# A change to a kernel

A Trainium2 kernel in Tile. Each change is traced through the code before it is run; then its result is given, and at the end why.

## The inputs

From the reference program:

~~~python
D_MODEL = 1024
BATCH = 1
SEQ = 256
DEPTH = 2
HEAD_DIM = 64
ATTN_HEADS = 8
ATTN_WIDTH = ATTN_HEADS * HEAD_DIM
GLA_HEADS = 4
GLA_DK = 64
GLA_DV = 128
GLA_K_WIDTH = GLA_HEADS * GLA_DK
GLA_V_WIDTH = GLA_HEADS * GLA_DV
GLA_GATE_RANK = 16
GLA_TAU = 16.0
GLA_CHUNK = 64
MIX_WIDTH = ATTN_WIDTH + GLA_V_WIDTH
IN_WIDTH = 3 * ATTN_WIDTH + 2 * GLA_K_WIDTH + 2 * GLA_V_WIDTH + GLA_GATE_RANK
D_FF = -(-8 * D_MODEL // (3 * 256)) * 256
ROPE_THETA = 500000.0
ROPE_DIM = HEAD_DIM // 4
DILATED_PATTERNS = ((128, 1), (512, 4), (2048, 16))
N_PATTERNS = len(DILATED_PATTERNS)
N_KEYS = DILATED_PATTERNS[0][0] // DILATED_PATTERNS[0][1] + 1
Q_BLOCK = 128
RMS_EPS = 1e-6
F32 = jnp.float32
DEPTH_2 = 1
N_HEADS_FOX = 8
N_HEADS_MOBA = 8
FOX_WIDTH = N_HEADS_FOX * HEAD_DIM
MOBA_WIDTH = N_HEADS_MOBA * HEAD_DIM
MIX_WIDTH_2 = FOX_WIDTH + MOBA_WIDTH
IN_WIDTH_2 = 3 * FOX_WIDTH + 3 * MOBA_WIDTH + N_HEADS_FOX
MOBA_BLOCK = 256
MOBA_TOPK = 3
MOBA_Q_CHUNK = 64
TOP_K = 4
def setup_inputs(seed=0):
    out = dict(first_inputs(seed))
    for name, value in second_inputs(seed + 1).items():
        if name != "x":
            out[name + "_2"] = value
    return out
def setup_inputs(seed=0):
    import zlib
    import numpy as np
    out = dict(_drawn_inputs(seed))
    spreads = {}
    factors = {'b_ada_2': 4.525,
     'g_pre_mix_2': 6.004,
     'g_post_mix_2': 5.861,
     'b_forget_2': 8.0,
     'rel_bias_2': 3.91,
     'g_pre_ffn_2': 2.726,
     'g_post_ffn_2': 8.0,
     'b_router_2': 6.478,
     'b_gate_up_2': 8.0,
     'b_down_2': 52.876}
    for name, (base, spread) in spreads.items():
        noise = np.random.default_rng([zlib.crc32(name.encode()), seed]).standard_normal(out[name].shape)
        drawn = base * np.exp(spread * noise) if base else spread * noise
        out[name] = jnp.asarray(drawn.astype(out[name].dtype))
    for name, factor in factors.items():
        out[name] = (out[name] * factor).astype(out[name].dtype)
    return out
~~~

## The kernel

This version passes the check below. Parts that the changes do not touch are left out, as marked.

~~~python
import math
from contextlib import ExitStack, contextmanager
import numpy as np
import concourse.bass as bass
import concourse.tile as tile
from concourse import mybir
F32 = mybir.dt.float32
BF16 = mybir.dt.bfloat16
F32R = mybir.dt.float32r
I32 = mybir.dt.int32
U32 = mybir.dt.uint32
AF = mybir.ActivationFunctionType
ALU = mybir.AluOpType
AX = mybir.AxisListType
PSUM = bass.MemoryType.PSUM
DRAM = bass.MemoryType.DRAM
P = 128
T = 256
D = 1024
KC = D // P
DFF = 2816
NF = DFF // P
NE = 32
# ... lines 24 to 26 left out
AHEAD = 2
# ... lines 28 to 33 left out
C_IOTA = P
def constants():
    c = np.zeros((P, NCST), np.float32)
    p = np.arange(P)
    half = 8
# ... lines 39 to 44 left out
    mult = ((dist >= 0) & (dist <= 128)).astype(np.int64)
# ... lines 46 to 62 left out
        same = (u // n) == (t // n)
        right = (t % n >= n // 2)[0]
        msk[:, P + i * 64:P + (i + 1) * 64] = (same & (u % n < n // 2))[:, right]
    idio = np.zeros((P, 2 * P), np.float32)
    idio[p, p] = 1.0
# ... lines 68 to 79 left out
def kernel_body(ctx, tc, I, out, stop=None, dbg=None):
    nc = tc.nc
    V, S, G, TE = nc.vector, nc.scalar, nc.gpsimd, nc.tensor
    cpool = ctx.enter_context(tc.tile_pool(name="cpool", bufs=1))
    xpool = ctx.enter_context(tc.tile_pool(name="xpool", bufs=1))
# ... lines 85 to 91 left out
    def nm(s):
        uid[0] += 1
        return f"{s}_{uid[0]}"
    def ps():
        return psum.tile([P, 512], F32, tag="ps", name=nm("ps"))
# ... lines 97 to 102 left out
    idio = cpool.tile([P, 2 * P], F32, name="idio")
# ... lines 104 to 107 left out
    gate = cpool.tile([P, 2, NE], F32, name="gate")
    posm = cpool.tile([P, 2, NE], F32, name="posm")
# ... lines 110 to 117 left out
        G.tensor_scalar(out=r[:, :n], in0=ss, scalar1=1.0 / width, scalar2=EPS, op0=ALU.mult, op1=ALU.add)
        G.tensor_tensor(out=r[:, :n], in0=r[:, :n], in1=mhalf[:, :n], op=ALU.pow)
        return r
    def square_sum(src, dst, scale=1.0):
        S.activation(jpool.tile([P, 512], BF16, tag="junk", name=nm("junk"))[:, :src.shape[1]], src, AF.Square, scale=scale, accum_out=dst)
    def rstd_row(halves, junk=None):
# ... lines 124 to 129 left out
        G.tensor_scalar(out=r[:, :1], in0=ss[:, 0:1], scalar1=ss[:, 1:2], scalar2=EPS, op0=ALU.add, op1=ALU.add)
        G.tensor_tensor(out=r[:, :1], in0=r[:, :1], in1=mhalf[:, :1], op=ALU.pow)
        return r
    def gain(row, queue=nc.scalar):
        g = npool.tile([P, D], F32, tag="gain", name=nm("gain"), bufs=3)
        queue.dma_start(g, row.partition_broadcast(P))
        return g
    def halves(a):
        return [a[:, i * 512:(i + 1) * 512] for i in range(2)]
# ... lines 139 to 158 left out
        def h(self, kc, tok=slice(0, T)):
            return self.hi[kc // 4][:, kc % 4, tok]
        def l(self, kc, tok=slice(0, T)):
# ... lines 162 to 173 left out
    def toks(t):
        return slice(t * P, (t + 1) * P)
# ... lines 176 to 201 left out
        TE.matmul(o, lhsT=ah, rhs=bh, start=first, stop=False)
        TE.matmul(o, lhsT=al, rhs=bh, start=False, stop=False)
        TE.matmul(o, lhsT=ah, rhs=bl, start=False, stop=last)
# ... lines 205 to 220 left out
    def mm_tok(o, x, piece, k0, nk, ks, t):
        wh, wl = piece.split()
        for k in range(2):
            kc = k0 + k
            sl = slice(k * 512, (k + 1) * 512)
            mm3(o, x.h(kc, toks(t)), x.l(kc, toks(t)), wh[:, sl], wl[:, sl], kc == ks[0], kc == ks[1])
    def mm_feat(o, x, piece):
        wh, wl = piece.split()
        for kc in range(KC):
            sl = slice(kc * P, (kc + 1) * P)
            mm3(o, wh[:, sl], wl[:, sl], x.h(kc), x.l(kc), kc == 0, kc == KC - 1)
    def side(todo, n=1):
        for _ in range(n):
            if todo:
                todo.pop(0)()
    def gemm_tok(w, c0, x, todo):
        o = [ps(), ps()]
        for i, p in enumerate(load_tok(w, c0, 0) + load_tok(w, c0, 4)):
            for t in range(2):
                mm_tok(o[t], x, p, 2 * i, KC, (0, KC - 1), t)
            side(todo)
        return o
    class First:
# ... lines 244 to 261 left out
        def run(self, x, stores, late, done):
# ... lines 263 to 269 left out
            for t in range(2):
                o = [ps(), ps()]
                for b, pieces in zip(o, self.pieces):
                    for i, p in enumerate(pieces):
                        mm_tok(b, x, p, 2 * i, KC, (0, KC - 1), t)
# ... lines 275 to 281 left out
    def gemm_feat(w, c0, x, evac, todo):
        for i in range(2):
            for j, p in enumerate(load_feat(w, c0 + 256 * i)):
                o = ps()[:, :T]
# ... lines 286 to 288 left out
    class Out:
# ... lines 290 to 292 left out
        def load(self, g):
            return [(half, 4 * g + 2 * i, p) for half in range(2) for i, p in enumerate(load_tok(self.w, half * 512, 4 * g))]
        def front(self, x, todo):
            self.banks = [[ps(), ps()] for _ in range(2)]
            for half, k0, p in self.load(0):
                for t in range(2):
                    mm_tok(self.banks[t][half], x, p, k0, KC, (0, KC - 1), t)
                side(todo)
            self.back = self.load(1)
        def rear(self, x, t, ready=None):
            for i, (half, k0, p) in enumerate(self.back):
                mm_tok(self.banks[t][half], x, p, k0, KC, (0, KC - 1), t)
                if i == 1 and ready is not None:
                    ready()
    def attention(qT, kbd, v1, bias, dst):
        sa, sb, sc = [], [], []
        for u in range(4):
# ... lines 310 to 312 left out
            def scores(t=t, h0=h0, nk=nk, st=st):
                s = st["s"] = mix.tile([P, 4, T], F32, tag="s", name=nm("s"), bufs=2)
                for pr in range(2):
                    q = ps()
                    qv = q[:, :2 * nk].rearrange("p (a k) -> p a k", a=2)
                    blk = h0 // 2 + pr
                    TE.matmul(qv, lhsT=qT[:, blk, toks(t)], rhs=kbd[:, blk, :, :nk], start=True, stop=True)
                    V.tensor_tensor(out=s[:, 2 * pr:2 * pr + 2, :nk], in0=qv, in1=bias(t, h0 + 2 * pr, 2), op=ALU.add)
# ... lines 321 to 326 left out
            def transposes(t=t, st=st):
                s = st["s"]
                pT = st["pT"] = mix.tile([P, 2, 4, P], F32, tag="pT", name=nm("pT"), bufs=2)
                for kt in range(t + 1):
                    q = ps()
                    for j in range(4):
                        TE.transpose(q[:, j * P:(j + 1) * P], s[:, j, kt * P:(kt + 1) * P], ident)
                    (V.tensor_copy if kt else S.copy)(pT[:, kt].rearrange("p a b -> p (a b)"), q)
            def values(t=t, h0=h0, st=st):
                o = ps()
                ov = o[:, :4 * 65].rearrange("p (a d) -> p a d", a=4)
                for j in range(4):
                    for kt in range(t + 1):
                        TE.matmul(ov[:, j, :], lhsT=st["pT"][:, kt, j, :], rhs=v1[:, kt, h0 + j, :], start=kt == 0, stop=kt == t)
                rec = small(4, "rec")
                V.reciprocal(rec, ov[:, :, 64])
                V.tensor_tensor(out=dst[:, t, h0 * 64:(h0 + 4) * 64].rearrange("p (a d) -> p a d", a=4), in0=ov[:, :, :64],
                                in1=rec.unsqueeze(2).to_broadcast([P, 4, 64]), op=ALU.mult)
# ... lines 345 to 348 left out
    def qk_transpose(src, t, dst, diag, scale):
        q = ps()
        for b in range(4):
            TE.transpose(q[:, b * P:(b + 1) * P], src[:, b * P:(b + 1) * P], ident)
        qv = q.rearrange("p (b k) -> p b k", b=4)
        if diag:
            for a in range(2):
                rows = slice(64 * a, 64 * a + 64)
                (V.tensor_copy if a else S.copy)(dst[rows, :, a, toks(t)], qv[rows])
        else:
            S.activation(dst[:, :, toks(t)], qv, AF.Copy, scale=scale)
    def rope(src, t):
# ... lines 361 to 365 left out
        V.tensor_tensor(out=a, in0=v, in1=cs[:, 0:8].unsqueeze(1).unsqueeze(1).to_broadcast(ab), op=ALU.mult)
        V.tensor_tensor(out=b, in0=v, in1=cs[:, 8:16].unsqueeze(1).unsqueeze(1).to_broadcast(ab), op=ALU.mult)
        V.tensor_tensor(out=v[:, :, 0, :], in0=a[:, :, 0, :], in1=b[:, :, 1, :], op=ALU.subtract)
        V.tensor_tensor(out=v[:, :, 1, :], in0=a[:, :, 1, :], in1=b[:, :, 0, :], op=ALU.add)
    def log_sigmoid(dst, z, shape, post):
        e = mix.tile(shape, F32, tag="pT", name=nm("lse"), bufs=2)
        V.scalar_tensor_tensor(e, z, -1.0, z, ALU.mult, ALU.min)
        S.activation(e, e, AF.Exp)
        S.activation(e, e, AF.Ln, bias=1.0)
# ... lines 375 to 377 left out
    def ada_step():
        g, half = divmod(ada["at"], 2)
        i = g % 6
        ada["at"] += 1
        if i + half == 0:
            ada["m"] = npool.tile([P, 512], F32, tag="mod", name=nm("modm"))
            ada["c"] = npool.tile([P, 24], F32, tag="modc", name=nm("modc"))
            ada["b"] = npool.tile([24, P], F32, tag="modb", name=nm("modb"))
            nc.sync.dma_start(ada["b"], I["b_ada"].rearrange("o (a f) -> (o a) f", f=P)[4 * g:4 * g + 24])
        m, col, row = ada["m"], ada["c"], ada["b"]
        r = wtile()
        nc.sync.dma_start(r.rearrange("p (k f) -> p k f", k=4), I["w_ada"][half * 512:(half + 1) * 512, g * 512:(g + 1) * 512].rearrange("(k p) f -> p k f", p=P))
        for k in range(4):
            w, c = r[:, k * 512:(k + 1) * 512], cond[:, 4 * half + k:4 * half + k + 1]
            if half + k:
                V.scalar_tensor_tensor(m, w, c, m, ALU.mult, ALU.add)
            else:
                V.tensor_scalar(out=m, in0=w, scalar1=c, scalar2=None, op0=ALU.mult)
        if half:
            q = ps()
            for j in range(4):
                TE.matmul(q[:, 4 * j:4 * j + 4], lhsT=m[:, j * P:(j + 1) * P], rhs=mhalf, start=True, stop=True)
            V.tensor_scalar_mul(col[:, 4 * i:4 * i + 4], q[:, 0:16].rearrange("p (a b) -> p a b", b=4)[:, :, 0], -2.0)
            if i == 5:
                q = ps()
                TE.transpose(q[0:24, :P], col, ident)
                V.tensor_tensor(out=row, in0=row, in1=q[0:24, :P], op=ALU.add)
                nc.scalar.dma_start(modd.rearrange("a (b f) -> (a b) f", f=P)[4 * g - 20:4 * g + 4], row)
    def mod_row(part, tag="xn", bufs=3):
        g = npool.tile([P, D], F32, tag=tag, name=nm("mod"), bufs=bufs)
        nc.scalar.dma_start(g, modd[part].partition_broadcast(P))
        return g
    def mixer1(lay, x, start, late, done, ready, gains):
        w = I["w_in"][lay]
        todo = []
        def tile_(shape, tag, bufs=1, dtype=F32):
            return mix.tile(shape, dtype, tag=tag, name=nm(tag), bufs=bufs)
        def f32r(tag, bufs=1, n=1024):
# ... lines 416 to 421 left out
        G.memset(kbd, 0.0)
        def rotated(o, t):
            a = tile_([P, 512], "s", 2)
            S.copy(a, o)
# ... lines 426 to 430 left out
        todo.append(start.run(x, [lambda: (f32r("big", 4), f32r("big", 4))] * 2 + [lambda: (f32r("pT", 2), f32r("pT", 2)), lambda: (f32r("A"), f32r("sr"))], late, first))
# ... lines 432 to 435 left out
        G.memset(v1[:, :, :, 64:65], 1.0)
        att = tile_([P, 2, 512], "att")
        def bias(t, h0, n):
            b = cst[:, C_DIL + (P if t == 0 else 0):C_DIL + T]
            return b.unsqueeze(1).to_broadcast([P, n, (t + 1) * P])
# ... lines 441 to 443 left out
        for t in range(2):
            S.copy(v1[:, t, :, :64], o[t].rearrange("p (a d) -> p a d", a=8))
        low = ps()[:, :T]
# ... lines 447 to 449 left out
        S.copy(lowT, low)
        G.memset(lowT[32:33, :], 1.0)
        G.memset(wg, 0.0)
# ... lines 453 to 456 left out
        def gates():
            z = tile_([P, 512], "pT", 2)
            q = ps()
            for t in range(2):
                TE.matmul(q[:, t * T:(t + 1) * T], lhsT=lowT[:, toks(t)], rhs=wg, start=True, stop=True)
            S.copy(z, q)
            log_sigmoid(z, z, [P, 512], 1.0 / 16.0)
            zv = z.rearrange("p (a b) -> p a b", a=2)
            S.copy(gh, zv)
# ... lines 466 to 469 left out
        G.memset(qbd, 0.0)
        def evac_gqk(b, o):
            if b < 2:
                for a in range(2):
                    rows = slice(64 * a, 64 * a + 64)
# ... lines 475 to 478 left out
        E = [[tile_([P, 8 * P], "big", 4) for _ in range(2)] for _ in range(2)]
        def decays(pr, t):
            for half in range(2):
                q = ps()
                c0 = t * P + half * 512
                TE.matmul(q, lhsT=gh[:, t, toks(pr)], rhs=wlev[:, c0:c0 + 512], start=True, stop=False)
                TE.matmul(q, lhsT=gl[:, t, toks(pr)], rhs=wlev[:, c0:c0 + 512], start=False, stop=True)
                S.activation(E[pr][t][:, half * 512:(half + 1) * 512], q, AF.Exp)
        if lay == 0:
            mskf = tile_([P, P + 7 * 64], "A")
            nc.scalar.dma_start(mskf, I["msk"])
            G.tensor_copy(msk, mskf)
        A = tile_([P, 2, 4, P], "A")
        X = tile_([P, 4, P], "X")
        G.memset(A, 0.0)
        kx = [None, None]
        def level(pr, t, i):
            Av = A[:, t, 2 * pr:2 * pr + 2, :]
            qs, ks = qbd[:, pr, t], kT[:, pr, toks(t)]
            if i < 0:
                q = ps()[:, :T]
                TE.matmul(q, lhsT=ks, rhs=qs, start=True, stop=True)
                V.copy_predicated(Av, msk[:, :P].unsqueeze(1).to_broadcast([P, 2, P]), q.rearrange("p (a k) -> p a k", a=2))
# ... lines 502 to 505 left out
            half = [P, 2, P // n, n // 2]
            e = E[pr][t][:, (1 - t + i) * P:(2 - t + i) * P]
            qt = tile_(half, "qt", 4)
            kt = tile_([P, P], "kt", 4)
            G.tensor_tensor(out=qt, in0=right(qs), in1=right(e.unsqueeze(1)).to_broadcast(half), op=ALU.mult)
            V.tensor_tensor(out=kt, in0=ks, in1=e, op=ALU.mult)
            q = ps()[:, :P]
            TE.matmul(q, lhsT=kt, rhs=qt.rearrange("p a b n -> p (a b n)"), start=True, stop=True)
            ms = msk[:, P + i * 64:P + (i + 1) * 64].rearrange("p (b n) -> p b n", n=n // 2)
            V.copy_predicated(right(Av), ms.unsqueeze(1).to_broadcast(half), q.rearrange("p (a b n) -> p a b n", a=2, n=n // 2))
        def cross(pr, t):
            if t == 0:
                kx[pr] = tile_([P, P], "kx", 2)
                V.tensor_tensor(out=kx[pr], in0=kT[:, pr, toks(0)], in1=E[pr][0][:, 0:P], op=ALU.mult)
            else:
                qx = tile_([P, 2, P], "qx", 1)
                e = E[pr][1][:, 7 * P:8 * P]
                G.tensor_tensor(out=qx, in0=qbd[:, pr, 1], in1=e.unsqueeze(1).to_broadcast([P, 2, P]), op=ALU.mult)
                qv = ps()[:, :T].rearrange("p (a k) -> p a k", a=2)
                TE.matmul(qv, lhsT=kx[pr], rhs=qx, start=True, stop=True)
                S.copy(X[:, 2 * pr:2 * pr + 2, :], qv)
# ... lines 527 to 532 left out
        def att_out(t):
# ... lines 534 to 536 left out
            V.scalar_tensor_tensor(att[:, t, :], att[:, t, :], r[:, 0:1], gmix[:, :512], ALU.mult, ALU.mult)
        def att_fill(t):
# ... lines 539 to 542 left out
            m.fill(att[:, t, :], (0,), toks(t))
# ... lines 544 to 546 left out
        for t in range(2):
            S.copy(gv[:, t, :], o[t])
# ... lines 549 to 552 left out
        for t in range(2):
            S.activation(sr[:, t, :], o[t], AF.Silu)
            V.tensor_tensor(out=sr[:, t, :], in0=sr[:, t, :], in1=gmix[:, 512:], op=ALU.mult)
        go = [tile_([P, 512], tag) for tag in ("gh", "gl")]
        def gla_out(t):
            q = ps()
            ov = q.rearrange("p (a d) -> p a d", a=4)
            for hd in range(4):
                if t == 1:
                    TE.matmul(ov[:, hd, :], lhsT=X[:, hd, :], rhs=gv[:, 0, toks(hd)], start=True, stop=False)
                TE.matmul(ov[:, hd, :], lhsT=A[:, t, hd, :], rhs=gv[:, t, toks(hd)], start=t == 0, stop=True)
# ... lines 564 to 567 left out
            for hd in range(4):
                V.scalar_tensor_tensor(go[t][:, toks(hd)], ov[:, hd, :], r[:, hd:hd + 1], sr[:, t, toks(hd)], ALU.mult, ALU.mult)
        def gla_fill(t):
            if t == 0:
                for part in (m.hi, m.lo):
                    part.append(tile_([P, 4, T], "pT", 2, F32R))
            m.fill(go[t], (1,), toks(t))
# ... lines 575 to 585 left out
    def ffn1(lay, x, start, late, done, ready):
        ah = ffn.tile([P, NF, T], F32R, tag="ah", name=nm("ah"))
        al = ffn.tile([P, NF, T], F32R, tag="al", name=nm("al"))
        def store():
            return [ffn.tile([P, 1024], F32R, tag="store", name=nm("store"), bufs=8) for _ in range(2)]
        def sg_tile():
            return ffn.tile([P, 512], F32, tag="sg", name=nm("sg"), bufs=2)
        def first(t, g, u):
            a = sg_tile()
            S.activation(a, g, AF.Silu)
            V.tensor_tensor(out=a, in0=a, in1=u, op=ALU.mult)
            return lambda: Split([ah[:, 0:4, :]], [al[:, 0:4, :]]).fill(a, (0,), toks(t))
        then = start.run(x, [store] * 4, late, first)
        for b in range(2, NF // 2):
            ws = [load_feat(I[name][lay], b * 256) for name in ("w_gate", "w_up")]
            for j in range(2):
                q = ps()
                for which in range(2):
                    mm_feat(q[:, which * T:(which + 1) * T], x, ws[which][j])
# ... lines 605 to 607 left out
                V.tensor_tensor(out=a, in0=a, in1=q[:, T:], op=ALU.mult)
                S.copy(ah[:, f, :], a)
                G.tensor_tensor(out=al[:, f, :], in0=a, in1=ah[:, f, :].bitcast(F32), op=ALU.subtract)
# ... lines 611 to 613 left out
        res = [[ps(), ps()], [ps(), ps()]]
        def mm_down(f, p, t, last=None):
# ... lines 616 to 618 left out
            for half in range(2):
                sl = slice(half * 512, (half + 1) * 512)
                mm3(res[t][half], ah[:, f, toks(t)], al[:, f, toks(t)], wh[:, sl], wl[:, sl], f == 0, last)
        pieces = []
        for b in range(NF // 2):
            r = wtile()
            nc.sync.dma_start(r.rearrange("p (k f) -> p k f", k=2), I["w_down"][lay][b * 256:(b + 1) * 256, :].rearrange("(k p) f -> p k f", p=P))
            for k in range(2):
                f = 2 * b + k
                pieces.append(Piece(r[:, k * D:(k + 1) * D], store if NF - 8 <= f < NF - 4 else None))
# ... lines 629 to 644 left out
    with ExitStack() as cx:
        jpool = cx.enter_context(tc.tile_pool(name="jpool", bufs=1))
        npool = cx.enter_context(tc.tile_pool(name="npool", bufs=1))
        wsp = cx.enter_context(tc.tile_pool(name="wsp", bufs=4))
        def xT():
            return Split(two(xpool.tile([P, KC, T], F32R, tag="xh", name=nm("xh"))), two(xpool.tile([P, KC, T], F32R, tag="xl", name=nm("xl"))))
        gpre = first_gain = gain(I["mix_pre_norm"][0], nc.sync)
# ... lines 652 to 658 left out
        cst = npool.tile([P, NCST], F32, name="cst")
        msk = npool.tile([P, P + 7 * 64], mybir.dt.uint8, name="msk")
        wlev = npool.tile([P, 9 * P], F32R, tag="wlev", name="wlev")
        cond = npool.tile([P, KC], F32, name="cond")
        def early():
            r = wtile()
            nc.scalar.dma_start(r[:, :9 * P], I["lev"])
            S.copy(wlev, r[:, :9 * P])
            rb = mix.tile([P, 8], F32, tag="kx", name="rb", bufs=2)
            G.memset(rb, 1.0)
            nc.gpsimd.dma_start(rb[0:NE, :], I["rel_bias"])
            oh = mix.tile([P, 384], F32, tag="X", name="oh")
            nc.gpsimd.dma_start(oh, I["oh"])
            q = ps()
            TE.matmul(q[0:8, :384], lhsT=rb, rhs=oh, start=True, stop=True)
            rv = mix.tile([8, 384], F32, tag="gkT", name="rv")
            V.tensor_copy(rv, q[0:8, :384])
            nc.gpsimd.dma_start(toep.rearrange("p a m -> a p m"), rv.unsqueeze(1).to_broadcast([8, P, 384]))
            S.activation(cond, cond, AF.Silu)
        def finish(gpost, gpre, shift, nxt):
            def done(t, banks):
                post_norm(t, banks, gpost())
                xn = normed(t, gpre(), shift=shift() if shift else None)
                return lambda: nxt.fill(xn, (0, 1), toks(t))
# ... lines 683 to 687 left out
        x.fill(xn0, (0, 1), toks(0))
# ... lines 689 to 693 left out
        late = lambda: x.fill(xn1, (0, 1), toks(1))
        for lay in range(2):
            g = {}
            def late_mix(late=late, lay=lay, g=g):
                late()
                queue = nc.scalar if lay else nc.sync
                g["mix"] = gain(I["gmix"][lay], queue)
                g["post"] = gain(I["mix_post_norm"][lay], queue)
                g["pre"] = gain(I["ffn_pre_norm"][lay], queue)
            nxt = xT()
            done = finish(lambda g=g: g["post"], lambda g=g: g["pre"], None, nxt)
            with tc.tile_pool(name="mix", bufs=1, side="right", reuse_waits="tile") as mix:
# ... lines 706 to 710 left out
            def late_ffn(late=late, lay=lay, g=g):
                late()
                g["post"] = gain(I["ffn_post_norm"][lay])
                if lay == 0:
                    g["pre"] = gain(I["mix_pre_norm"][1])
                else:
                    g["pre"] = gain(I["g_pre_mix"][0])
                    V.scalar_tensor_tensor(g["pre"], mod_row(1), 1.0, g["pre"], ALU.add, ALU.mult)
                    g["shift"] = mod_row(0, "gain", 3)
            nxt = xT()
            done = finish(lambda g=g: g["post"], lambda g=g: g["pre"], (lambda g=g: g["shift"]) if lay else None, nxt)
            with tc.tile_pool(name="ffn", bufs=1, side="right", reuse_waits="tile") as ffn:
# ... lines 723 to 726 left out
        def mixer2(x, start, late, done):
# ... lines 728 to 735 left out
            kbd_a, kbd_b = [tile_([P, 4, 2, T], "kbd", 2) for _ in range(2)]
            v1_a, v1_b = [tile_([P, 2, 8, 65], "v1", 2) for _ in range(2)]
            keep = [f32r("s", 2), f32r("s", 2), f32r("pT", 2), f32r("pT", 2)]
            mb = tile_([P, 8, T], "mb")
            fT, one, cum = [tile_([8, T], tag) for tag in ("fT", "one", "cum")]
            qT_a, qT_b = [tile_([P, 4, T], "qT", 2) for _ in range(2)]
            keep += [f32r("fb0", pool=mixb), f32r("att", pool=mixb), f32r("fb1", n=2048, pool=mixb)]
            g["router"] = npool.tile([P, KC * NE + NE + P], F32, tag="mod", name="rc")
            for v1, kbd in ((v1_a, kbd_a), (v1_b, kbd_b)):
                G.memset(v1[:, :, :, 64:65], 1.0)
                G.memset(kbd, 0.0)
            def first(t, a, b):
                for v1, o in ((v1_a, a), (v1_b, b)):
                    S.copy(v1[:, t, :, :64], o.rearrange("p (a d) -> p a d", a=8))
            start.run(x, [lambda: keep[0:2], lambda: keep[2:4], lambda: keep[4:6], lambda: (keep[6][:, :1024], keep[6][:, 1024:])], late, first)
            f = ps()[:, :T]
# ... lines 752 to 759 left out
            def forget():
                log_sigmoid(fT, fT, [8, T], -1.0)
                G.memset(one, 1.0)
                V.tensor_tensor_scan(cum, one, fT, 0.0, ALU.mult, ALU.add)
                nc.scalar.dma_start(cumd, cum)
                nc.scalar.dma_start(fb1, cumd.partition_broadcast(P))
                G.tensor_tensor(out=fb0, in0=fb1[:, :, :P], in1=cst[:, C_CAU + P:C_CAU + T].unsqueeze(1).to_broadcast([P, 8, P]), op=ALU.add)
                G.tensor_tensor(out=fb1, in0=fb1, in1=cst[:, C_CAU:C_CAU + T].unsqueeze(1).to_broadcast([P, 8, T]), op=ALU.add)
            todo.append(forget)
            att = [out_([P, 2, 512], "att"), npool.tile([P, 2, 512], F32, tag="xn", name="att_b", bufs=3)]
# ... lines 770 to 775 left out
            def evac_k(kbd):
                def run(b, o):
                    for a in range(2):
                        rows = slice(64 * a, 64 * a + 64)
                        (V.tensor_copy if a else S.copy)(kbd[rows, b, a, :], o[rows])
# ... lines 781 to 792 left out
            for t in range(2):
                m.fill(att[0][:, t, :], (0,), toks(t))
# ... lines 795 to 797 left out
            todo += [lambda: (bc[0](), bb[2](), ba[3]()), lambda: (bc[2](), bb[1]()), lambda: (bc[1](), bb[3]()), lambda: (bc[3](), m.fill(att[1][:, 0, :], (1,), toks(0)))]
# ... lines 799 to 801 left out
            def rear():
                end.rear(m, 0)
                m.fill(att[1][:, 1, :], (1,), toks(1))
# ... lines 805 to 818 left out
        def late_mix(late=late):
            late()
            g["post"] = gain(I["g_post_mix"][0])
            V.tensor_tensor(out=g["post"], in0=g["post"], in1=mod_row(2), op=ALU.mult)
            g["pre"] = gain(I["g_pre_ffn"][0])
            V.scalar_tensor_tensor(g["pre"], mod_row(4), 1.0, g["pre"], ALU.add, ALU.mult)
            g["shift"] = mod_row(3, "gain", 3)
            gf = npool.tile([P, 2 * 8], F32, tag="gf", name="gf")
            nc.sync.dma_start(gf[:, 0:8], I["g_post_ffn"].rearrange("o (p c) -> (o p) c", c=8))
            nc.scalar.dma_start(gf[:, 8:16], modd[5:6].rearrange("o (p c) -> (o p) c", c=8))
            G.tensor_tensor(out=gf[:, 0:8], in0=gf[:, 0:8], in1=gf[:, 8:16], op=ALU.mult)
            nc.scalar.dma_start(lastd.rearrange("o (p c) -> (o p) c", c=8), gf[:, 0:8])
            rc = g["router"]
            nc.scalar.dma_start(rc[:, :KC * NE].rearrange("p (k e) -> p k e", k=KC), I["w_router"].rearrange("(k p) e -> p k e", p=P))
            nc.scalar.dma_start(rc[:, KC * NE:KC * NE + NE], I["b_router"][0].partition_broadcast(P))
            nc.scalar.dma_start(rc[:, KC * NE + NE:], I["tri"])
        xm = xpool.tile([P, 2, D], F32, tag="xh", name="xm")
        xf = xpool.tile([P, KC, T], F32, tag="xl", name="xf")
        def done(t, banks):
            post_norm(t, banks, g["post"])
            if stop == "mix2":
                return lambda: None
            normed(t, g["pre"], dst=xm[:, t, :], shift=g["shift"])
            def rest():
                for c in range(0, KC, 4):
                    q = ps()
                    for j in range(4):
                        TE.transpose(q[:, j * P:(j + 1) * P], xm[:, t, (c + j) * P:(c + j + 1) * P], ident)
                    (V.tensor_copy if c else S.copy)(xf[:, c:c + 4, toks(t)], q.rearrange("p (a b) -> p a b", a=4))
            return rest
        iot = idio[:, C_IOTA:C_IOTA + NE]
        def route(t):
            if t == 0:
                rw = g["rw"] = npool.tile([P, 512], F32, tag="xn", name="rw", bufs=3)
                G.memset(rw[:, :P], 1.0)
            rw, rc = g["rw"], g["router"]
            wr, br = rc[:, :KC * NE].rearrange("p (k e) -> p k e", k=KC), rc[:, KC * NE:KC * NE + NE]
            sel, lg, ex = (rw[:, P + NE * (3 * t + i):P + NE * (3 * t + i + 1)] for i in range(3))
            q = ps()
            for kc in range(KC):
                TE.matmul(q[:, :NE], lhsT=xf[:, kc, t * P:(t + 1) * P], rhs=wr[:, kc, :], start=kc == 0, stop=kc == KC - 1)
            V.tensor_tensor(out=lg, in0=q[:, :NE], in1=br, op=ALU.add)
            top = spool.tile([P, 8], F32, tag="top", name=nm("top"), bufs=2)
            V.max(top, lg)
            ntop = spool.tile([P, 1], F32, tag="ntop", name=nm("ntop"), bufs=2)
            V.tensor_scalar_mul(ntop, top[:, 0:1], -1.0)
            eg = spool.tile([P, 4], F32, tag="eg", name=nm("eg"), bufs=2)
            se = spool.tile([P, 1], F32, tag="se", name=nm("se"), bufs=2)
            S.activation(eg, top[:, 0:4], AF.Exp, bias=ntop[:, 0:1], accum_out=se)
            S.activation(ex, lg, AF.Exp, bias=ntop[:, 0:1])
            ix = spool.tile([P, 8], U32, tag="ix", name=nm("ix"), bufs=2)
            V.max_index(ix, top, lg)
            ixf = spool.tile([P, 8], F32, tag="ixf", name=nm("ixf"), bufs=2)
            V.tensor_scalar_add(ixf, ix, 1.0)
            V.tensor_scalar(out=sel, in0=iot, scalar1=ixf[:, 0:1], scalar2=None, op0=ALU.is_equal)
            for j in range(1, 4):
                V.scalar_tensor_tensor(sel, iot, ixf[:, j:j + 1], sel, ALU.is_equal, ALU.add)
            V.reciprocal(se, se)
            V.scalar_tensor_tensor(gate[:, t, :], ex, se[:, 0:1], sel, ALU.mult, ALU.mult)
        def onehot(dst, slot0, pm, g=None):
            V.tensor_scalar(out=dst, in0=idio[:, C_IOTA + slot0:C_IOTA + slot0 + dst.shape[1]], scalar1=pm, scalar2=g, op0=ALU.is_equal,
                            op1=ALU.bypass if g is None else ALU.mult)
# ... lines 881 to 892 stand in the diff
            sel = [rw[:, P + 3 * NE * i:P + 3 * NE * i + NE] for i in range(2)]
            q = ps()
            TE.matmul(q[:, :NE], lhsT=tri, rhs=sel[t], start=True, stop=t == 0)
            if t:
                TE.matmul(q[:, :NE], lhsT=ones, rhs=sel[0], start=False, stop=True)
            V.scalar_tensor_tensor(posm[:, t, :], q[:, :NE], 1.0, sel[t], ALU.add, ALU.mult)
            if t:
                q = ps()
                for i in range(2):
                    TE.matmul(q[:, :NE], lhsT=ones, rhs=sel[i], start=i == 0, stop=i == 1)
                V.tensor_copy(cnt[:, :NE], q[:, :NE])
# ... lines 904 to 911 stand in the diff
        with tc.tile_pool(name="mix", bufs=1, side="right", reuse_waits="tile") as mix:
            rear = mixer2(x, starts[4], late_mix, done)
        ring2 = ctx.enter_context(tc.tile_pool(name="ring2", bufs=1, side="right", reuse_waits="tile"))
        turn = [0]
        def etile():
            i = RING2[turn[0] % len(RING2)]
            turn[0] += 1
            if i < 0:
                return wtile()
            return (ring2 if i < 8 else ring3 if i < 14 else ring4).tile([P, 2048], F32, tag=f"w{i}", name=nm("w2"))
        class Expert:
            def __init__(self, up, down, split=False):
                self.up, self.down, self.ws, self.wd, self.split = up, down, [], [], split
            def load(self, n):
                for _ in range(n):
                    r = etile()
                    if len(self.ws) < KC:
                        nc.sync.dma_start(r, self.up(len(self.ws)))
                        self.ws.append(r)
                    else:
                        k = len(self.wd)
                        if self.split and k == KC // 2 - 1:
                            for i in range(2):
                                nc.sync.dma_start(r[:, i * D:(i + 1) * D], self.down(k)[i * P:(i + 1) * P])
                        else:
                            nc.sync.dma_start(r.rearrange("p (k f) -> p k f", k=2), self.down(k).rearrange("(k p) f -> p k f", p=P))
                        self.wd.append(r)
            def rest(self):
                self.load(KC + KC // 2 - len(self.ws) - len(self.wd))
        def expert(e):
            return Expert(lambda kc: I["w_gate_up"][e, kc * P:(kc + 1) * P, :], lambda b: I["w_down_2"][e, b * 256:(b + 1) * 256, :], e == NE - 1)
        first = expert(0)
        first.load(EARLY)
        rear()
        if stop == "mix2":
            return dump(h)
    with ExitStack() as cx:
        mo = cx.enter_context(tc.tile_pool(name="mo", bufs=2, reuse_waits="tile"))
        bhi = mo.tile([P, 512], F32R, name="bhi", bufs=1)
        blo = mo.tile([P, 512], F32R, name="blo", bufs=1)
        mo2 = cx.enter_context(tc.tile_pool(name="mo2", bufs=2, reuse_waits="tile"))
        ball = mo2.tile([P, 512], F32, tag="g", name="ball", bufs=1)
        for q in range(4):
            nc.sync.dma_start(ball[NE * q:NE * q + NE, :], I["b_gate_up"][:, 512 * q:512 * q + 512])
        acc = xpool.tile([P, 2, D], F32, tag="xl", name="acc")
        G.memset(acc, 0.0)
        S.copy(bhi, ball)
        V.tensor_sub(blo, ball, bhi.bitcast(F32))
        ring4 = cx.enter_context(tc.tile_pool(name="ring4", bufs=1, reuse_waits="tile"))
        ring3 = cx.enter_context(tc.tile_pool(name="ring3", bufs=1, reuse_waits="tile"))
        def g1(banks, xt, ws, kcs):
            for kc in kcs:
                for b in range(2):
                    for a in range(2):
                        c0 = b * D + a * 512
                        TE.matmul(banks[b][64 * a:64 * a + 64, :], lhsT=xt[:, kc, :], rhs=ws[kc][:, c0:c0 + 512], start=kc == 0, stop=kc == KC - 1)
        def bias(banks, e):
            pick = mo.tile([P, 4, 64], F32R, tag="pick", name=nm("pick"), bufs=1)
            G.tensor_copy(pick, ident.rearrange("p (q e) -> p q e", q=4)[:, :, e:e + 1].to_broadcast([P, 4, 64]))
            for part in (bhi, blo):
                for b in range(2):
                    TE.matmul(banks[b], lhsT=pick[:, 2 * b:2 * b + 2, :].rearrange("p a n -> p (a n)"), rhs=part, start=False, stop=False)
        def act(a, banks):
# ... lines 975 to 978 left out
            V.tensor_tensor(out=a, in0=a, in1=gl, op=ALU.mult)
            V.scalar_tensor_tensor(a, ln, 1.0, a, ALU.add, ALU.mult)
        def g2(a, wd, y, row):
            q = ps()
            for j in range(4):
                TE.transpose(q[:, j * P:(j + 1) * P], a[:, j * P:(j + 1) * P], ident)
            aT = mo2.tile([P, 4, P], F32, tag="aT", name=nm("aT"), bufs=1)
            S.copy(aT.rearrange("p a b -> p (a b)"), q)
            qs = [ps(), ps()]
            for f in range(KC):
                for b, q in enumerate(qs):
                    c0 = (f % 2) * D + b * 512
                    TE.matmul(q[64 * b:64 * b + 64, :], lhsT=aT[:, f % 4, 64 * (f // 4):64 * (f // 4) + 64], rhs=wd[f // 2][:, c0:c0 + 512], start=f == 0, stop=f == KC - 1)
            S.copy(y[row:row + 64, 0:512], qs[0][0:64, :])
            V.tensor_copy(y[row:row + 64, 512:1024], qs[1][64:128, :])
        def turned(pT, pg):
            n = pg.shape[2]
            q = ps()
            for t in range(2):
                TE.transpose(q[0:n, t * P:(t + 1) * P], pg[:, t, :], ident)
            S.copy(pT[0:n, :], q[0:n, :T])
        def combine(pT, y):
            for t in range(2):
                for a, b in zip(halves(acc[:, t, :]), halves(y)):
                    q = ps()
                    TE.matmul(q, lhsT=pT[:, toks(t)], rhs=b, start=True, stop=True)
                    V.tensor_tensor(out=a, in0=a, in1=q, op=ALU.add)
        def carry(banks, again=False):
            for t in range(2):
                for a, q in zip(halves(acc[:, t, :]), banks[t]):
                    if again:
                        TE.matmul(q, lhsT=ident, rhs=a, start=False, stop=True)
                    TE.matmul(q, lhsT=ident, rhs=a, start=True, stop=False)
        def extra_xt(slot0, pm):
            pos = mo.tile([P, 2, 32], F32, tag="opos", name=nm("opos"), bufs=1)
            for t in range(2):
                onehot(pos[:, t, :], slot0, pm(t))
            xt = mo2.tile([P, KC, 32], F32, tag="aT", name=nm("oxt"), bufs=1)
            q = ps()
            for kc in range(KC):
                for t in range(2):
                    TE.matmul(q[:, 32 * kc:32 * kc + 32], lhsT=xm[:, t, kc * P:(kc + 1) * P], rhs=pos[:, t, :], start=t == 0, stop=t == 1)
            S.copy(xt.rearrange("p k n -> p (k n)"), q[:, :KC * 32])
            return xt
        def extra_in(a, xt, sel, ws):
            banks = [ps()[:, :256] for _ in range(2)]
            for k, part in enumerate((bhi, blo)):
                for b in range(2):
                    for i in range(4):
                        TE.matmul(banks[b][32 * i:32 * i + 32, :], lhsT=sel(2 * b + i // 2).to_broadcast([P, 32]),
                                  rhs=part[:, 256 * (i % 2):256 * (i % 2) + 256].bitcast(F32), start=k == 0, stop=False)
            for kc in range(KC):
                for b in range(2):
                    for i in range(4):
# ... lines 1033 to 1067 stand in the diff
        dense.close()
        psum = ctx.enter_context(tc.tile_pool(name="psum2", bufs=4, space=PSUM))
        first.rest()
        nxt = begin(0, first)
        y = pg = last = None
        for e in range(NE):
            j = e % 2
# ... lines 1075 to 1083 stand in the diff
            a = mo2.tile([P, 512], F32, tag="g", name=nm("g"), bufs=1)
            act(a, banks)
            ne = spool.tile([1, 1], I32, tag="ne", name=nm("ne"), bufs=2)
            G.tensor_copy(ne, cnt[0:1, e:e + 1])
            n = nc.values_load(ne[0:1, 0:1], engines=[mybir.EngineType.PE, mybir.EngineType.Activation, mybir.EngineType.DVE],
                               min_val=0, max_val=T)
            more = [mo2.tile([P, 256], F32, tag="og", name=nm("og"), bufs=2) for _ in range(2)]
# ... lines 1091 to 1115 stand in the diff
                onehot(pg[:, t, rows], 0, posm[:, t, e:e + 1], gate[:, t, e:e + 1])
            if j:
                pT = mo2.tile([P, T], F32, tag="pT", name=nm("pT"), bufs=1)
                turned(pT, pg)
            if e + 1 == NE:
                fin = [[psum.tile([P, 512], F32, tag="g1", name=nm("fin")) for _ in range(2)] for _ in range(2)]
                carry(fin)
            g2(a, w.wd, y, 64 * j)
            with tc.If(n > 64):
                extra_out(more[0], 64, pm, gt, w.wd)
                with tc.If(n > 96):
                    extra_out(more[1], 96, pm, gt, w.wd)
                if e + 1 == NE:
                    carry(fin, True)
            if e + 1 < NE:
                nxt = begin(e + 1, nw)
            if j:
                last = pT, y
        cmax = spool.tile([1, 1], I32, tag="ne", name="cmax", bufs=2)
        V.tensor_copy(cmax, cnt[0:1, NE:NE + 1])
        most = nc.values_load(cmax[0:1, 0:1], min_val=0, max_val=T)
        with tc.If(most > 128):
            both = mo2.tile([P, 2, 8, NE], F32, tag="g", name="both", bufs=1)
            now, then = both[:, 0], both[:, 1]
            V.tensor_scalar_add(now[:, 0:2, :], posm, -128.0)
            V.tensor_copy(now[:, 2:4, :], gate)
            V.tensor_copy(now[:, 4:8, :], ident.rearrange("p (q e) -> p q e", q=4))
            with tc.For_i(0, NE, 1) as ei:
                w = Expert(lambda kc: I["w_gate_up"][bass.ds(ei, 1), kc * P:(kc + 1) * P, :].rearrange("o p f -> (o p) f"),
                           lambda b: I["w_down_2"][bass.ds(ei, 1), b * 256:(b + 1) * 256, :].rearrange("o p f -> (o p) f"))
                w.rest()
                for c in range(4):
                    a1 = mo2.tile([P, 256], F32, tag="og", name=nm("og"), bufs=2)
                    extra_in(a1, extra_xt(32 * c, lambda t: now[:, t, 0:1]), lambda q: now[:, 4 + q, 0:1], w.ws)
                    extra_out(a1, 32 * c, lambda t: now[:, t, 0:1], lambda t: now[:, 2 + t, 0:1], w.wd)
                V.tensor_copy(then[:, :, :NE - 1], now[:, :, 1:])
                V.tensor_copy(now[:, :, :NE - 1], then[:, :, :NE - 1])
            carry(fin, True)
        r = []
        for t in range(2):
            for q, a in zip(fin[t], halves(last[1])):
                TE.matmul(q, lhsT=last[0][:, toks(t)], rhs=a, start=False, stop=True)
            r.append(rstd_row(fin[t], lambda: mo2.tile([P, 512], F32, tag="g", name=nm("junk"), bufs=1)))
            for a, q, g in zip(halves(acc[:, t, :]), fin[t], halves(gp2)):
                V.tensor_tensor(out=a, in0=q, in1=g, op=ALU.mult)
        for t in range(2):
            for a, b, o in zip(halves(acc[:, t, :]), halves(h[:, t, :]), halves(out[t * P:(t + 1) * P, :])):
                V.scalar_tensor_tensor(b, a, r[t][:, 0:1], b, ALU.mult, ALU.add)
                nc.sync.dma_start(o, b)
def layout(inputs):
    a = {k: np.ascontiguousarray(v) for k, v in inputs.items()}
    return {
        "x": a["x"][0], **constants(), "c": a["c_2"][0].reshape(KC, P).T,
# ... lines 1169 to 1175 left out
        "w_gate_up": a["w_gate_up_2"][0], "b_gate_up": a["b_gate_up_2"][0], "w_down_2": a["w_down_2"][0], "b_down": a["b_down_2"][0],
    }
_OUTS = [((T, D), "float32")]
def kernel(**inputs):
# ... lines 1180 to 1187 left out
    out = nc.dram_tensor("out_0_dram", (T, D), F32, kind="ExternalOutput").ap()
# ... lines 1189 to 1192 left out
    return r.results[0]["out_0_dram"].reshape(1, T, D)
~~~

## The check

Each version is built for the chip and then run in the instruction-level simulator with its race detector on. The run must end, and the outputs must be finite and agree with the reference within bounds. A version can fail by a data race, a semaphore race, a deadlock, NaN or inf, wrong values, a read of memory that it has not written, or a refusal by the build. The simulator fills memory that was never written with NaN and refuses most reads of bytes that still belong to an earlier tile. Tile gives a tile its slot at its first write; tiles of one tag take their slots in the order in which the code first writes them, while other ready work may be reordered; a deadlock over slots is found when the kernel is built. The race detector takes semaphore waits and drains, with what follows from them, as order. Queue order serves between TensorE's matmuls and transposes, except in the row-tile case below; on another engine it does not order a compute instruction's write after an earlier compute instruction's read, whatever the distance. It also counts as data races, when nothing orders them, two engines on one PSUM bank and 32-partition quadrant, reads included; two matmuls from different row tiles of one tiling mode into one bank and quadrant; and two Pool instructions in which different Q7 cores both read or both write the same 16 partitions, the cores being counted from each operand's start partition. A wait on an engine's compute instruction covers its earlier compute instructions. Most reads of SBUF or PSUM bytes last written under another tensor's name are refused, padding included.

## Change 1, to the kernel above

~~~diff
--- before.py
+++ after.py
@@ -881,12 +881,12 @@
         def spread(pos, e, ts=(0, 1)):
             for j in range(2):
                 for t in ts:
-                    onehot(pos[:, t, 64 * j:64 * j + 64], 0, posm[:, t, e + j:e + j + 1])
+                    onehot(pos[:, t, 96 * j:96 * j + 96], 0, posm[:, t, e + j:e + j + 1])
         def pick_up(banks, pos, ts=(0, 1)):
             for kc in range(KC):
                 for t in ts:
-                    TE.matmul(banks[kc // 4][:, P * (kc % 4):P * (kc % 4) + P], lhsT=xm[:, t, kc * P:(kc + 1) * P], rhs=pos[:, t, :],
-                              start=kc % 4 + t == 0, stop=kc % 4 + t == 4)
+                    TE.matmul(banks[kc // 2][:, 192 * (kc % 2):192 * (kc % 2) + 192], lhsT=xm[:, t, kc * P:(kc + 1) * P], rhs=pos[:, t, :],
+                              start=kc % 2 + t == 0, stop=kc % 2 + t == 2)
         def slots(t):
             rw, tri = g["rw"], g["router"][:, KC * NE + NE:]
             ones = rw[:, :P]
@@ -904,8 +904,8 @@
                 V.tensor_reduce(out=cnt[:, NE:NE + 1], in_=q[:, :NE], axis=AX.X, op=ALU.max)
         def gather(t):
             if t == 0:
-                g["pos"] = npool.tile([P, 2, P], F32, tag="gain", name="pos", bufs=3)
-                g["xt"] = [ps() for _ in range(2)]
+                g["pos"] = npool.tile([P, 2, 192], F32, tag="gain", name="pos", bufs=3)
+                g["xt"] = [ps() for _ in range(4)]
             spread(g["pos"], 0, (t,))
             pick_up(g["xt"], g["pos"], (t,))
         mixb = cx.enter_context(tc.tile_pool(name="mixb", bufs=1))
@@ -1033,35 +1033,43 @@
                         c0 = b * D + 256 * i
                         TE.matmul(banks[b][32 * i:32 * i + 32, :], lhsT=xt[:, kc, :], rhs=ws[kc][:, c0:c0 + 256], start=False, stop=kc == KC - 1)
             act(a, banks)
+        def combine4(pT, y):
+            for t in range(2):
+                for i in range(4):
+                    q, r, a = ps()[:, :256], slice(32 * i, 32 * i + 32), acc[:, t, 256 * i:256 * i + 256]
+                    TE.matmul(q, lhsT=pT[r, toks(t)], rhs=y[r, :], start=True, stop=True)
+                    V.tensor_tensor(out=a, in0=a, in1=q, op=ALU.add)
+        def copies4(v):
+            return v.unsqueeze(1).to_broadcast([P, 4, 32])
         def extra_out(a, slot0, pm, gt, wd):
-            pg = mo.tile([P, 2, 32], F32, tag="opos", name=nm("opg"), bufs=1)
+            pg = mo.tile([P, 2, P], F32, tag="opg", name=nm("opg"), bufs=1)
             for t in range(2):
-                onehot(pg[:, t, :], slot0, pm(t), gt(t))
+                V.tensor_scalar(out=pg[:, t, :].rearrange("p (a b) -> p a b", a=4), in0=copies4(idio[:, C_IOTA + slot0:C_IOTA + slot0 + 32]),
+                                scalar1=pm(t), scalar2=gt(t), op0=ALU.is_equal, op1=ALU.mult)
             q = ps()
             for j in range(2):
                 TE.transpose(q[:, j * P:(j + 1) * P], a[:, j * P:(j + 1) * P], ident)
             aT = mo2.tile([P, 2, P], F32, tag="aT", name=nm("oaT"), bufs=1)
             S.copy(aT.rearrange("p a b -> p (a b)"), q[:, :256])
-            oT = mo2.tile([32, T], F32, tag="oT", name=nm("oT"), bufs=1)
+            oT = mo2.tile([P, T], F32, tag="oT", name=nm("oT"), bufs=1)
             turned(oT, pg)
             q = ps()[:, :256]
             for f in range(KC):
                 for i in range(4):
                     c0 = (f % 2) * D + 256 * i
                     TE.matmul(q[32 * i:32 * i + 32, :], lhsT=aT[:, f % 2, 32 * (f // 2):32 * (f // 2) + 32], rhs=wd[f // 2][:, c0:c0 + 256], start=f == 0, stop=f == KC - 1)
-            oy = mo2.tile([32, D], F32, tag="oy", name=nm("oy"), bufs=1)
-            for i in range(4):
-                S.copy(oy[:, 256 * i:256 * i + 256], q[32 * i:32 * i + 32, :])
-            combine(oT, oy)
+            oy = mo2.tile([P, 256], F32, tag="oy", name=nm("oy"), bufs=1)
+            S.copy(oy, q)
+            combine4(oT, oy)
         def gathered(banks):
-            xt = mo.tile([P, KC, P], F32, tag="xt", name=nm("xt"), bufs=1)
+            xt = mo.tile([P, KC, 192], F32, tag="xt", name=nm("xt"), bufs=1)
             for i, q in enumerate(banks):
-                (V.tensor_copy if i else S.copy)(xt[:, 4 * i:4 * i + 4, :].rearrange("p a b -> p (a b)"), q)
+                (V.tensor_copy if i % 2 else S.copy)(xt[:, 2 * i:2 * i + 2, :].rearrange("p a b -> p (a b)"), q[:, :384])
             return xt
         def begin(e, w):
             banks = [psum.tile([P, 512], F32, tag="g1", name=nm("g1")) for _ in range(2)]
-            xe = xt[:, :, 64 * (e % 2):64 * (e % 2) + 64]
-            g1(banks, xe, w.ws, range(AHEAD))
+            xe = xt[:, :, 96 * (e % 2):96 * (e % 2) + 96]
+            g1(banks, xe[:, :, 0:64], w.ws, range(AHEAD))
             bias(banks, e)
             return w, banks, xe
         xt = gathered(g["xt"])
@@ -1075,9 +1083,9 @@
             rows = slice(64 * j, 64 * j + 64)
             w, banks, xe = nxt
             if j and e + 1 < NE:
-                pos = mo2.tile([P, 2, P], F32, tag="pos", name=nm("pos"), bufs=1)
+                pos = mo2.tile([P, 2, 192], F32, tag="pos", name=nm("pos"), bufs=1)
                 spread(pos, e + 1)
-            g1(banks, xe, w.ws, range(AHEAD, KC))
+            g1(banks, xe[:, :, 0:64], w.ws, range(AHEAD, KC))
             if e + 1 < NE:
                 nw = expert(e + 1)
                 nw.rest()
@@ -1091,25 +1099,29 @@
             pm, gt = (lambda t: posm[:, t, e:e + 1]), (lambda t: gate[:, t, e:e + 1])
             sel = lambda q: ident[:, NE * q + e:NE * q + e + 1]
             with tc.If(n > 64):
-                extra_in(more[0], extra_xt(64, pm), sel, w.ws)
+                extra_in(more[0], xe[:, :, 64:96], sel, w.ws)
                 with tc.If(n > 96):
                     extra_in(more[1], extra_xt(96, pm), sel, w.ws)
             if e + 1 == NE:
                 gp2 = mo.tile([P, D], F32, tag="xt", name="gp2", bufs=1)
                 nc.scalar.dma_start(gp2, lastd[0].partition_broadcast(P))
             elif j:
-                banks = [ps() for _ in range(2)]
+                banks = [ps() for _ in range(4)]
                 pick_up(banks, pos)
                 xt = gathered(banks)
             if j == 0:
                 if last is not None:
                     combine(*last)
                 if e == NE // 2:
-                    gT = mo2.tile([NE, T], F32, tag="oT", name="gT", bufs=1)
-                    bd = mo2.tile([NE, D], F32, tag="oy", name="bd", bufs=1)
-                    nc.scalar.dma_start(bd, I["b_down"])
-                    turned(gT, gate)
-                    combine(gT, bd)
+                    g4 = mo.tile([P, 2, P], F32, tag="opg", name="g4", bufs=1)
+                    gT = mo2.tile([P, T], F32, tag="oT", name="gT", bufs=1)
+                    bd = mo2.tile([P, 256], F32, tag="oy", name="bd", bufs=1)
+                    for i in range(4):
+                        nc.scalar.dma_start(bd[32 * i:32 * i + 32, :], I["b_down"][:, 256 * i:256 * i + 256])
+                    for t in range(2):
+                        G.tensor_copy(g4[:, t, :].rearrange("p (a b) -> p a b", a=4), copies4(gate[:, t, :]))
+                    turned(gT, g4)
+                    combine4(gT, bd)
                 y = mo.tile([P, D], F32, tag="y", name=nm("y"), bufs=1)
                 pg = mo2.tile([P, 2, P], F32, tag="pg", name=nm("pg"), bufs=1)
             for t in range(2):
~~~

### Trace

1. The hunks in order.
- `spread`, `pick_up`: 96 slots per expert; two 192-column `kc` groups per bank; new `start` and `stop` tests.
- `gather`: `pos` becomes [P, 2, 192] on tag "gain"; four `ps()` tiles.
- New `combine4` (matmuls with 32 contraction rows, operands at partitions 32i, one `ps()` each) and `copies4`.
- `extra_out`: `pg` on new tag "opg" [P, 2, P]; `oT` [P, T]; `oy` [P, 256]; one `S.copy`.
- `gathered`, `begin`: `xt` [P, KC, 192], read from `q[:, :384]`; `xe` 96 wide.
- Expert loop: `pos` 192 wide; `extra_in(more[0], xe[:, :, 64:96], ...)`; four `ps()` banks; the `b_down` block goes through `g4`, `gT`, `bd`, `combine4`.

2. `spread`: `onehot` reads `idio[:, C_IOTA:C_IOTA + 96]`, columns 128..223 of 256, in bounds. `extra_xt(96, pm)` already reads columns 224..255 as slots 97..128, so the iota covers the range. j=0 writes `pos` columns 0..95 and j=1 writes 96..191. All 192 columns are written per t.

3. `pick_up` flags. Bank `kc // 2`, columns 0..191 or 192..383. In the loop the order for bank 0 is (kc0,t0) start, (kc0,t1), (kc1,t0), (kc1,t1) stop. Does kc1 without start add onto stale data? The Trainium skill, "PSUM — Partial Sum Buffer", states that the first-matmul flag clears the written-bits of the whole bank, and that a later matmul overwrites where the bit is clear. So (kc1,t0) overwrites columns 192..383 and (kc1,t1) adds. In `gather` the order is t=0 for all kc, then t=1: (kc0,t0) start, (kc1,t0) overwrite, then both add. There is one start per bank, and `kc % 2 + t == 2` is the last write. `gathered` copies 384 columns into `xt[:, 2i:2i+2, :]`, 2 × 192 = 384; ScalarE takes banks 0 and 2, VectorE 1 and 3, one engine per bank.

4. Four live `ps` tiles. In the expert loop `psum2` has `bufs=4`, so "ps" owns four slots. Is any other `ps` tile live across `pick_up`? `g2` and `turned` come later in the code, and the tiles of the previous `g2` are released by their copies. The If block has ended. All four slots are obtainable, and `gathered` frees them. In `gather`, four tiles of the `dense` pool stay live from `gather(0)` through `gather(1)`, while `slots(1)` takes others one at a time. `Out.front` holds four banks in that pool with other `ps()` users running, so it has more than four slots. Whether two `end.banks` are still live at `gather(0)` depends on the call order and the `bufs` count, and both are left out.

5. Lifetime of `xe`. For odd e, `xe` was bound in `begin(e, ...)` to the old `xt`. The read of `xe[:, :, 64:96]` inside `tc.If(n > 64)` stands in the code before `xt = gathered(banks)` and before `gp2`, which share tag "xt" with one slot. The new tile's first write waits for the old tile's release, which includes that read. The columns were written by `gathered` under the same tile name. For e=0 they are `xt` columns 64..95, for e=1 columns 160..191, slots 65..96, the same data `extra_xt(64, pm)` produced. The removed call took away one "opos" and one "aT" tile; `extra_out` still allocates "aT" after `g2` releases its own.

6. `extra_out` values. `pg[p, t, 32a+b]` holds gate × (slot = slot0+b+1) for each a. `turned` has n=128, so `oT[32a+b, tok]` is four stacked copies. `q` partitions 32i..32i+31 hold output columns 256i..256i+255, and all 128 partitions are written, so `S.copy(oy, q)` reads written bytes only. `combine4` with i=0: `oT[0:32]` against `oy[0:32]` adds into `acc[:, t, 0:256]`. With i=3: partitions 96..127, columns 768..1023. The sum equals the old `combine`. The `in0` of the new `tensor_scalar` is a zero-step broadcast of an SBUF fp32 read on VectorE, with two fp32 pointer scalars at partition 0: legal operands.

7. The `b_down` block at e=16, outside any If. `bd[32i:32i+32]` gets `b_down[:, 256i:256i+256]` by four DMAs with disjoint destinations, each element named once. `G.tensor_copy` reads `gate[:, t, :]` and writes `g4`, both SBUF from partition 0, so each Q7 core keeps to its own 16 partitions. Its Pool neighbours, the `pick` and `ne` copies, also start at partition 0. All of `g4`, `gT` and `bd` are written before they are read. The product is the sum over e of gate × `b_down`, per column quarter.

8. Row tiles in `combine4`. The Trainium skill, "TensorE: Matmul & The Clock Gate", states that the tile row follows the operands' start partition, at 0, 32, 64 or 96. Both operands start at 32i, so the position is legal. Each matmul writes 128 partitions, all four quadrants of its bank. The four row tiles run without mutual order, so is one bank shared? Each takes a fresh `ps()`, padded to a bank, and live tiles do not share one. With four slots, matmuls 0..3 (t=0) fill them. Matmul 4 (t=1, row tile 0) reuses whichever frees first. If that slot was written by another row tile, its release includes `V.tensor_tensor(out=a, in0=a, in1=q, ...)`, which waited on that matmul's semaphore. The new matmul waits on that VectorE read, so a chain of semaphore waits orders the two writes. The next full-array user, `turned` or `carry`, is covered the same way.

9. The add in `combine4` has one SBUF input and one PSUM input, both from partition 0. Successive writes to `acc` are tracked by Tile on the same tile. `carry(fin, True)` follows `extra_out` inside the If and reads the updated `acc`.

10. SBUF space per partition in the expert phase. `mo`: "xt" goes from 8×128×4 = 4096 to 6144 bytes (+2048), and "opg" adds 2×128×4 = 1024. `mo2`: "pos" goes from 1024 to 1536 (+512), "oT" stays at 1024, and "oy" drops from 4096 to 1024 (−3072). The net is +512 bytes. In `npool`, 1536 bytes fit under the 4096 of "gain". The ring sizes and other pools are partly left out, so the total cannot be formed.

11. Weighing. No fault certain on every schedule was found: flags, indices, first writes and values all trace correctly. Two possible faults rest on unseen lines and would appear at the build: the +512 bytes against a tightly packed SBUF, and four held banks in `gather`. The riskiest printed access is the row-tiled matmul of `combine4`, closed by its own `ps()[:, :256]` per matmul and the VectorE read that releases each slot. The version is expected to pass.

Verdict before the run: it passes the check (chance of passing: 70 in 100).

### Result

The version passed the check.

## Why change 1 passed

A near version failed with a data race:

~~~text
PsumBankConflict: PSUM bank conflict (core 0): PE WRITE(ps_1588_8893) and the earlier PE WRITE(ps_1588_8893) both use PSUM bank 4, partitions 0-31, and nothing orders them: the earlier instruction is PE instruction #4842 and engine PE is only synchronized with PE instructions through #4841. PSUM collision: two Tensor Engine matmuls from different row tiles (stationary operands at SBUF partitions 0 and 32, tiling mode 32x128) write the same PSUM bank quadrant (partitions 0-127 and 0-127) without ordering. The PE array runs different row tiles of one tiling mode concurrently; on trn2 this is NRT error 1004 (PSUM_COLLISION) at 4 or more fp32 columns per matmul and silently wrong sums at 1-2 col [cut]
~~~

From that version to this one:

~~~diff
--- before.py
+++ after.py
@@ -1036,9 +1036,7 @@
         def combine4(pT, y):
             for t in range(2):
-                for half, a in enumerate(halves(acc[:, t, :])):
-                    q = ps()
-                    for i in range(2):
-                        r = slice(64 * half + 32 * i, 64 * half + 32 * i + 32)
-                        TE.matmul(q[:, 256 * i:256 * i + 256], lhsT=pT[r, toks(t)], rhs=y[r, :], start=True, stop=True)
+                for i in range(4):
+                    q, r, a = ps()[:, :256], slice(32 * i, 32 * i + 32), acc[:, t, 256 * i:256 * i + 256]
+                    TE.matmul(q, lhsT=pT[r, toks(t)], rhs=y[r, :], start=True, stop=True)
                     V.tensor_tensor(out=a, in0=a, in1=q, op=ALU.add)
         def copies4(v):
~~~

The most fragile place is `combine4`. Its matmuls take `pT[r, toks(t)]` and `y[r, :]` from partitions 0, 32, 64 and 96, which are four row tiles, and each writes all 128 partitions of its output.

The Trainium skill, "PSUM — Partial Sum Buffer", states that different row tiles cannot use one bank at the same time and that software must order them. The check gives TensorE queue order no weight between two matmuls from different row tiles of one tiling mode into one bank and quadrant.

The line `q, r, a = ps()[:, :256], ...` inside `for i in range(4)` gives each row tile its own tile, hence its own bank. A reused slot is released by `V.tensor_tensor(out=a, in0=a, in1=q, ...)`, which waited on the earlier matmul.

The near version took one `q = ps()` per half and wrote `q[:, 256 * i:256 * i + 256]` for i=0 and i=1. With half=0 the operands start at partitions 0 and 32, as the message names them: two PE writes to `ps_1588_8893`, bank 4, #4842 not synchronized. Disjoint columns do not help, because the conflict is per bank and quadrant. Message and skill page agree on error 1004 at four or more fp32 columns; these matmuls have 256. Neither version was run on a chip.

The trace in hindsight. Step 8 decided it: one `ps()` per row-tiled matmul, with slot reuse ordered through the VectorE read. One sentence of step 8 is wrong: `carry` does not reuse a `ps` slot, since it writes the `fin` tiles of tag "g1". It follows `combine4` by reading `acc`, which the VectorE add writes. The verdict does not rest on that sentence.

Step 2 took the iota's 128 values from the use in `extra_xt(96, pm)`, since the lines that fill the iota half of `idio` are left out. Step 4 rested on the unprinted `bufs` and call order of the `dense` pool, and step 10 could not form the SBUF total; its net of +512 bytes recounts as 2048 + 1024 + 512 − 3072. The result settles both build doubts: the four banks in `gather` were obtainable and the pools fit.

To carry over. When a change adds matmuls whose 32-row operands start at different partitions, check that no two of them of one tiling mode write the same PSUM bank and quadrant, even at disjoint columns, unless a semaphore wait or an explicit drain lies between them. One PSUM tile per row tile closes this.
